# A change to a kernel

A Trainium2 kernel in raw Bass. Each change is traced through the code before it is run; then its result is given, and at the end why.

## The inputs

From the reference program:

~~~python
D_MODEL = 1024
BATCH = 1
SEQ = 256
DEPTH = 2
CHUNK = 64
N_A_LAYERS = DEPTH // 2
N_B_LAYERS = DEPTH - N_A_LAYERS
RWKV_HEAD = 64
RWKV_HEADS = D_MODEL // RWKV_HEAD
DECAY_LORA = 64
A_LORA = 64
GATE_LORA = 160
LNX_EPS = 64e-5
DA_HEAD_DIM = 64
DA_HEADS = D_MODEL // (2 * DA_HEAD_DIM)
DA_V_DIM = 2 * DA_HEAD_DIM
ROPE_DIM = DA_HEAD_DIM // 4
ROPE_THETA = 500000.0
Q_BLOCK = 128
SUBLN_EPS = 1e-5
D_FF = ((8 * D_MODEL + 3 * 256 - 1) // (3 * 256)) * 256
NORM_EPS = 1e-6
DEPTH_2 = 1
GRID_W = 64
CTX_LEN = 256
HG_DIM = 128
HG_WIDTH = D_MODEL // 2
HG_HEADS = HG_WIDTH // HG_DIM
MLP_WIDTH = D_MODEL - HG_WIDTH
MLP_HEADS = 4
MLP_DIM = MLP_WIDTH // MLP_HEADS
MLP_CHUNK = 128
SCAN_CHUNK = 32
MIX_WIDTH = HG_WIDTH + MLP_WIDTH
PROJ_WIDTH = 5 * HG_WIDTH + 2 * MLP_WIDTH
D_FF_2 = 2816
CONV_W = 3
EPS = 1e-6
_drawn_inputs = setup_inputs
def setup_inputs(seed=0):
    out = dict(first_inputs(seed))
    for name, value in second_inputs(seed + 1).items():
        if name != "x":
            out[name + "_2"] = value
    return out
def setup_inputs(seed=0):
    import zlib
    import numpy as np
    out = dict(_drawn_inputs(seed))
    spreads = {}
    factors = {'rw_w1': 3.411,
     'rw_w2': 3.428,
     'rw_lnx_w': 4.044,
     'kv_g': 3.62,
     'k_norm_g': 5.536,
     'da_q_norm_g': 5.339,
     'da_lam_q2': 3.422,
     'da_subln_g': 5.789,
     'ctx_2': 8.0,
     'c_ctx_2': 8.0,
     'b_ada_2': 3.47,
     'norm_mix_2': 2.689,
     'norm_ffn_2': 2.844,
     'hg_norm_2': 6.037,
     'sgu_norm_g_2': 4.995,
     'sgu_norm_b_2': 8.0,
     'b_spatial_2': 5.621,
     'conv_b_2': 8.0}
    for name, (base, spread) in spreads.items():
        noise = np.random.default_rng([zlib.crc32(name.encode()), seed]).standard_normal(out[name].shape)
        drawn = base * np.exp(spread * noise) if base else spread * noise
        out[name] = __import__('jax').numpy.asarray(drawn.astype(out[name].dtype))
    for name, factor in factors.items():
        out[name] = (out[name] * factor).astype(out[name].dtype)
    return out
~~~

## The kernel

This version passes the check below. Parts that the changes do not touch are left out, as marked.

~~~python
import concourse.bass as bass
from concourse import mybir
from contextlib import ExitStack
import math
import numpy as np
F32 = mybir.dt.float32
F32R = mybir.dt.float32r
I32 = mybir.dt.int32
ALU = mybir.AluOpType
ACT = mybir.ActivationFunctionType
AXX = mybir.AxisListType.X
P = 128
D = 1024
KT = D // P
S = 256
TT = S // P
CH = 64
FF = 2816
FT = FF // P
LEV = 7
# ... lines 21 to 24 left out
NORM_EPS = 1e-6
LNX_EPS = 64e-5
SUBLN_EPS = 1e-5
CHUNK = KT * 512
HALF = CHUNK // 2
RING = 5
SHARED = ("gu0", "gu2")
DVE_SHARE = 6
HIGHS = 3
NBANK = 8
PAIR_N = FT // 2
# ... lines 36 to 46 stand in the diff
    for name, n in table:
        out[name] = (at, n)
        at += n
    return out, at
COL_AT, NCOL = offsets(COLS)
CON_AT, NCON = offsets(CONS)
ROW_AT, NROW = offsets(ROWS)
W_AT, N_WIDE = offsets([("lora1", 1), ("lora2", 1), ("k", 2), ("r", 2), ("v", 2), ("o", 2), ("gu0", 11), ("kv", 4), ("aq", 2),
                        ("awo", 2), ("gu1", 11), ("ada", 12), ("in", 7), ("mo", 2), ("gu2", 11)])
IN_ORDER = (0, 1, 3, 2, 4, 5, 6)
# ... lines 57 to 91 left out
def build(nc, wide, down, x_t, ctx_t, cols, cons, rows, w_sp, out):
    with ExitStack() as ctx:
# ... lines 94 to 102 left out
        def sem(name):
            if name not in sems:
                sems[name] = ctx.enter_context(nc.semaphore(name))
            return sems[name]
# ... lines 107 to 120 left out
        def const(name, i=0, n=P):
            return con[:, CON_AT[name][0] + i:CON_AT[name][0] + i + n]
        def flat(t):
            return t[:, :, :].rearrange("p a b -> p (a b)")
        def piece(t, j):
            return flat(t)[:, 512 * j:512 * (j + 1)]
# ... lines 127 to 130 left out
        ident = const("ident")
# ... lines 132 to 137 left out
        def place(key, among=tuple(range(NBANK))):
            turn[among] = turn.get(among, -1) + 1
            place_at(key, among[turn[among] % len(among)])
        unit_end = {}
        mids = [0]
        def unit_mid(stage, i, half):
            mids[0] += 1
            unit_end[UNIT_NO[(stage, i, half)]] = ("unit_used", mids[0])
        def unit_job(stage, i, half, key):
            unit_end[UNIT_NO[(stage, i, half)]] = key
# ... lines 148 to 152 left out
        def plan_tokens(stage, c, keys):
            for key in keys:
                place(key)
            unit_mid(stage, c, 0)
            unit_job(stage, c, 1, keys[-1])
# ... lines 158 to 192 left out
        for pair in PAIRS:
# ... lines 194 to 203 left out
            for l in range(1, LEV):
                for what in ("y", "dx", "xt") if l < LEV - 1 else ("y", "dxt"):
                    for g in pair:
                        place((what, g, l))
            for what in ("q0", "sa0", "st", "q1", "sa1", "yt"):
                for g in pair:
                    place((what, g))
        for n in ("ymean", "yvar"):
            for j in range(4):
                place((n, j))
        plan_proj("o")
        place(("norm", 1))
        plan_ffn(0, lambda c: [("ada", c - 1)] if c >= 1 else (), (("ada", 10), ("ada", 11), ("norm", 2)))
        place(("norm", 3))
        plan_proj("ak")
        plan_proj("aq")
        for n in ("aksum", "aqsum"):
            for j in range(4):
                place((n, j))
        plan_tokens("av", 0, [("av", 0), ("av", 1)])
        for n in ("akrot", "aqrot"):
# ... lines 225 to 244 stand in the diff
                 [("cstate", d) for d in range(2)] if c == 7 else ())
        place(("norm", 5))
        def plan_in(d):
            if d in IN_TOKENS:
                plan_tokens("in", d, [("in", d, 0), ("in", d, 1)])
            else:
                for j in range(2):
                    place(("in", d, j))
                    unit_job("in", d, j, ("in", d, j))
        for d in range(4):
            plan_in(d)
        for t in range(TT):
            place(("diag", t))
# ... lines 258 to 277 left out
        def bank_of(key):
            return banks[jobs[key][0]]
        def wait_full(eng, key):
            b, use = jobs[key]
            eng.wait_ge(full[b], use + 1)
        def wait_freed(eng, key):
            b, use = jobs[key]
            eng.wait_ge(free[b], use + 1)
        def wait_unit(eng, u):
            end = unit_end[u]
            if end[0] == "unit_used":
                eng.wait_ge(sem("unit_used"), end[1])
# ... lines 290 to 296 left out
        class Lane:
            def __init__(self, eng, name):
                self.eng, self.sem, self.n = eng, sem(name), 0
            def go(self, ins):
                self.n += 1
                ins.then_inc(self.sem, 1)
            def settle(self):
                self.eng.wait_ge(self.sem, self.n)
            def step(self, ins):
                self.go(ins)
                self.settle()
        def spread(ap, shape):
            return ap.unsqueeze(1).to_broadcast(shape)
# ... lines 310 to 345 left out
        ak_t, aq_t, ao_t = buf[4], buf[6], buf[9]
        k_sq, q_sq, ao_sq = buf[7], buf[9], buf[3]
        av_tok = buf[5][:, :, :].rearrange("p (t a) b -> p t (a b)", t=TT)
        turn_t = buf[8]
        prob = buf[7][:, :, :].rearrange("p (w i q) n -> p w i (q n)", w=2, i=2)
        Q_COLS = [slice(0, P), slice(P, 3 * P)]
# ... lines 352 to 366 left out
        f_c = work[:, 0, :, :].rearrange("p (d t) n -> p d t n", d=2)
        v_c = work[:, 1, 0:2, :]
# ... lines 369 to 388 left out
        mx = tiny[:, 168:176].rearrange("p (w n) -> p w n", w=2)
        sums = tiny[:, 176:184].rearrange("p (w n) -> p w n", w=2)
# ... lines 391 to 397 left out
        ISS = CH ** -0.5
# ... lines 399 to 405 left out
        with nc.Block() as block:
# ... lines 407 to 432 left out
            def _(pe):
                mm = nc.tensor.matmul
                def open_bank(key):
                    b, use = jobs[key]
                    if use > 0:
                        pe.wait_ge(free[b], use)
                    return banks[b]
                def close(ins, key):
                    ins.then_inc(full[jobs[key][0]], 1)
                def arrived(stage, i, half):
                    u = UNIT_NO[(stage, i, half)]
                    pe.wait_ge(sem("unit_low"), u + 1)
                    if stage in SHARED:
                        pe.wait_ge(sem("unit_low_rest"), FT * SHARED.index(stage) + 2 * i + half + 1)
                    return unit_views(u)[1:]
                def split_mm(bank, lhs, rhs, start, stop):
                    (al, ah), (bl, bh) = lhs, rhs
                    mm(bank, ah, bh, start=start, stop=False)
                    mm(bank, ah, bl, start=False, stop=False)
                    return mm(bank, al, bh, start=False, stop=stop)
                def tile_of(name, kt, tok=slice(0, S)):
                    return low_of(name)[:, kt, tok], high_of(name)[:, kt, tok]
                def wait_part(name, kt):
                    pe.wait_ge(sem("part_low"), part_value(name, kt // 2))
# ... lines 457 to 477 left out
                def tokens(stage, i, keys, x, first, which=(0, 1)):
                    for half in which:
                        w = arrived(stage, i, half)
                        for t in range(TT):
                            bank = banks[jobs[keys[t]][0]] if half else open_bank(keys[t])
                            for k in range(KT // 2):
                                kt = KT // 2 * half + k
                                if first and t == 0:
                                    wait_part(x, kt)
                                last = split_mm(bank[:, :], tile_of(x, kt, slice(t * P, (t + 1) * P)), [z[:, k, :] for z in w],
                                                kt == 0, kt == KT - 1)
                            if half:
                                close(last, keys[t])
                        if not half:
                            last.then_inc(sem("unit_used"), 1)
# ... lines 493 to 510 left out
                def down_pair(n, c):
# ... lines 512 to 519 left out
                    last.then_inc(sem("unit_used"), 1)
# ... lines 521 to 564 left out
                sums_over("kksum", const("head_sum"), buf[1], lambda j: pe.wait_ge(sem("kk_sq"), 1))
# ... lines 566 to 577 left out
                for pair in PAIRS:
# ... lines 579 to 590 left out
                    if pair[0] == 0:
                        sums_over("bonus", const("head_sum"), a_t, lambda j: pe.wait_ge(sem("bonus_in"), 2 * j + 2))
# ... lines 593 to 601 left out
                    for g in pair:
                        nm = work[:, g % 2, 0, :]
                        pe.wait_ge(sem(f"nm_ready{g % 2}"), LEV * (g // 2) + 1)
# ... lines 605 to 608 left out
                    for l in range(1, LEV):
                        for g in pair:
                            nm, x, xt, y = (work[:, g % 2, i, :] for i in range(4))
                            pe.wait_ge(sem(f"nm_ready{g % 2}"), LEV * (g // 2) + l + 1)
# ... lines 613 to 639 left out
                    for what in ("q0", "sa0", "st", "q1", "sa1", "yt"):
                        for g in pair:
# ... lines 642 to 646 left out
                            if what == "sa0":
                                wait_freed(pe, ("q0", g))
                                wait_freed(pe, ("dxt", g, LEV - 1))
# ... lines 650 to 687 left out
                sums_over("yvar", const("head_sum"), y_sq, lambda j: pe.wait_ge(sem("y_sq"), j + 1))
                project("o", "y")
                norm(1)
                def ada_sum(c):
                    pe.wait_ge(sem("ada_read"), 2 * c + 2)
                    bank = open_bank(("ada", c))
# ... lines 694 to 697 left out
                    close(last, ("ada", c))
                def rest_of_context():
                    ada_sum(10)
                    ada_sum(11)
                    norm(2)
                feed_forward(0, lambda c: ada_sum(c - 1) if c >= 1 else None, rest_of_context)
                norm(3)
                project("ak", "hkv")
                project("aq", "hq")
                for i, name in enumerate(("aksum", "aqsum")):
                    sums_over(name, const("head_sum"), (k_sq, q_sq)[i], lambda j: pe.wait_ge(sem("head_sq"), 4 * i + j + 1))
                tokens("av", 0, [("av", 0), ("av", 1)], "hkv", False)
# ... lines 710 to 750 stand in the diff
                def context_states(c):
                    if c == 4:
                        pe.wait_ge(sem("ctx_log"), 1)
                        for d in range(2):
                            tri = const("score_mask", (0, 2)[d] * P)
                            for t in range(TT):
                                bank = open_bank(("csum", d, t))
                                other = t == d
                                last = mm(bank[:, :], tri, f_c[:, d, t, :], start=True, stop=not other)
                                if other:
                                    last = mm(bank[:, :], const("ones"), f_c[:, d, 1 - t, :], start=False, stop=True)
                                close(last, ("csum", d, t))
                    if c == 7:
                        pe.wait_ge(sem("ctx_k"), 1)
                        for d in range(2):
                            bank = open_bank(("cstate", d))
# ... lines 767 to 807 left out
                pe.wait_ge(sem("wgt_ready"), LEV + 1)
# ... lines 809 to 848 left out
            def _(eng):
# ... lines 850 to 852 left out
                def release(ins, key):
                    ins.then_inc(free[jobs[key][0]], 1)
                def split_to(n):
                    while done[0] < min(n, len(UNITS)):
# ... lines 857 to 861 left out
                        act_(hi, raw, ACT.Copy).then_inc(sem("unit_high"), 1)
                        done[0] += 1
                def ahead(stage, i, half):
                    split_to(UNIT_NO[(stage, i, half)] + HIGHS + 1)
                def part_of(name, j):
                    eng.wait_ge(sem("part_raw"), part_value(name, j))
                    act_(piece(high_of(name), j), piece(value_of(name), j), ACT.Copy).then_inc(sem("part_high"), 1)
# ... lines 869 to 871 left out
                def square(n, src, j):
                    act_(piece(NORM_SQ[n], j), piece(src, j), ACT.Square).then_inc(sem("norm_sq"), 1)
                def root(n):
                    wait_full(eng, ("norm", n))
                    act_(rstd[:, :], bank_of(("norm", n))[:, 0:S], ACT.Ln, scale=1.0 / D, bias=eps_norm).then_inc(free[jobs[("norm", n)][0]], 1)
                    wait_freed(eng, ("norm", n))
                    act_(rstd[:, :], rstd[:, :], ACT.Exp, scale=-0.5).then_inc(sem("norm_root"), 1)
# ... lines 879 to 887 left out
                def tokens_out(stage, c, keys, dst):
                    ahead(stage, c, 0)
                    for t in range(TT):
                        wait_full(eng, keys[t])
                        release(act_(dst(t), bank_of(keys[t])[:, :], ACT.Copy), keys[t])
                    ahead(stage, c, 1)
                def rsqrt_of(jobs_out, n, eps, signal):
# ... lines 895 to 897 left out
                    for key, dst in jobs_out:
                        wait_freed(eng, key)
                        act_(dst, dst, ACT.Exp, scale=-0.5).then_inc(sem(signal), 1)
                def gate_high(n, f):
                    wait_freed(eng, ("gu", n, f))
                    wait_act_slot(eng, n, f)
                    act_(act_high(f), act_value(f), ACT.Copy).then_inc(sem("act_high"), 1)
# ... lines 905 to 932 left out
                for i in range(2):
                    eng.dma_start(flat(lora_out[i]), lora2[i]).then_inc(sem("lora2_in"), 16)
# ... lines 935 to 959 left out
                act_(flat(buf[1]), flat(kk_t), ACT.Square).then_inc(sem("kk_sq"), 1)
# ... lines 961 to 969 left out
                for j in range(4):
                    act_(piece(buf[1], j), piece(buf[1], j), ACT.Exp, scale=-0.5).then_inc(sem("kk_root"), 1)
# ... lines 972 to 974 left out
                act_(flat(w_t), flat(w_t), ACT.Exp, scale=-DECAY_SCALE).then_inc(sem("decay_a"), 1)
                act_(send, send, ACT.Exp, scale=-DECAY_SCALE).then_inc(sem("decay_s"), 1)
                act_(grow_t, cum_t, ACT.Exp, scale=-DECAY_SCALE).then_inc(sem("decay_r"), 1)
                eng.wait_ge(sem("decay_r"), 1)
                act_(cum_t, cum_t, ACT.Exp, scale=DECAY_SCALE).then_inc(sem("decay_bk"), 1)
# ... lines 980 to 1010 left out
                for j in range(4):
                    eng.wait_ge(sem("y_centered"), j + 1)
                    act_(piece(y_sq, j), piece(y_t, j), ACT.Square).then_inc(sem("y_sq"), 1)
# ... lines 1014 to 1037 left out
                for name, dst, sq in (("ak", ak_t, k_sq), ("aq", aq_t, q_sq)):
                    for j in range(5):
                        if j < 4:
                            wait_full(eng, (name, j))
                            release(act_(piece(dst, j), bank_of((name, j))[:, :], ACT.Copy), (name, j))
                            ahead(name, j // 2, j % 2)
                        if j:
                            wait_freed(eng, (name, j - 1))
                            act_(piece(sq, j - 1), piece(dst, j - 1), ACT.Square).then_inc(sem("head_sq"), 1)
                rsqrt_of([((name, j), piece(sq, j)) for name, sq in (("aksum", k_sq), ("aqsum", q_sq)) for j in range(4)],
                         CH, eps_norm, "head_root")
                for c in range(2):
                    tokens_out("av", c, [("av", 2 * c), ("av", 2 * c + 1)], lambda t: av_tok[:, t, 512 * c:512 * (c + 1)])
                eng.wait_ge(sem("lam_in"), 1)
                act_(lam_t, lam_t, ACT.Exp).then_inc(sem("lam_exp"), 1)
                def square_heads(j):
                    wait_freed(eng, ("ao", 2 * j))
                    wait_freed(eng, ("ao", 2 * j + 1))
                    act_(piece(ao_sq, j), piece(ao_t, j), ACT.Square).then_inc(sem("ao_sq"), 1)
                def root_heads(j):
                    rsqrt_of([(("aosum", j), piece(ao_sq, j))], P, eps_sub, "ao_root")
# ... lines 1059 to 1085 stand in the diff
                part_of("ao", 3)
                project_resid("awo", 4)
                parts("ffn1")
                def context_gates(c):
                    if c == 1:
                        for d in range(2):
                            for t in range(TT):
                                wait_freed(eng, ("ctx", d, t))
                        act_(ck, cf, ACT.Sigmoid, scale=-1.0).then_inc(sem("gate_k"), 1)
                        eng.wait_ge(sem("gate_abs"), 1)
                        own.step(act_(c_log, c_log, ACT.Exp, scale=-1.0))
                        act_(c_log, c_log, ACT.Ln, bias=one_col).then_inc(sem("gate_log1p"), 1)
                    if c == 4:
                        for d in range(2):
                            for t in range(TT):
                                wait_full(eng, ("csum", d, 1))
                                release(act_(f_c[:, d, t, :], bank_of(("csum", d, t))[:, :], ACT.Exp), ("csum", d, t))
# ... lines 1103 to 1126 left out
                act_(x_log, x_log, ACT.Ln, bias=one_col).then_inc(sem("gate_log1p"), 1)
                act_(xk, xf, ACT.Sigmoid, scale=-1.0).then_inc(sem("gate_k"), 1)
# ... lines 1129 to 1133 left out
                def level_exp(l):
# ... lines 1135 to 1140 left out
                    for i, z in enumerate((suf_t, pre_t)):
                        act_(halves_all(wgt[l % 2], b)[i], halves_all(z, b)[i], ACT.Exp).then_inc(sem("wgt_exp"), 1)
# ... lines 1143 to 1156 left out
                eng.wait_ge(sem("sums_ready"), LEV + 2)
                act_(qd_t[:, 0:4, :], pre_t[:, 0:4, :], ACT.Exp).then_inc(sem("qd_exp"), 1)
                act_(qd_t[:, 4:8, :], suf_t[:, 4:8, :], ACT.Exp).then_inc(sem("qd_exp"), 1)
# ... lines 1160 to 1170 left out
                for j in range(2):
                    wait_freed(eng, ("go", j))
# ... lines 1173 to 1183 left out
                for f in range(FT):
# ... lines 1185 to 1188 left out
                    act_(grid(f)[:, 1:5, 1:65], bank_of(key)[:, S:2 * S].rearrange("p (r c) -> p r c", c=64), ACT.Copy).then_inc(sem("grid_in"), 1)
                    if f >= 4:
                        wait_freed(eng, ("gu", 2, f - 4))
                    act_(gate_tmp(f), bank_of(key)[:, S:2 * S], ACT.Identity, scale=pcol("conv_w", 9 * f + TAPS.index((1, 1))),
                         bias=pcol("conv_b", f)).then_inc(sem("tap_in"), 1)
# ... lines 1194 to 1206 left out
            def _(pool):
# ... lines 1208 to 1226 left out
                            nc.gpsimd.tensor_tensor(nm, scores[g % 2][:, :, 0:P], spread(const("right_left", l * P), [P, 4, P]),
                                                    ALU.mult).then_inc(sem(f"nm_ready{g % 2}"), 1)
# ... lines 1229 to 1260 left out
                add = nc.gpsimd.tensor_tensor
                pool.wait_ge(sem("sums_ready"), 1)
                for l in range(LEV + 1):
# ... lines 1264 to 1273 left out
                    add(sl, sl, sr[:, :, 0:1].to_broadcast([P, n, b]), ALU.add).then_inc(sem("sums_ready"), 1)
                    pool.wait_ge(sem("sums_ready"), l + 2)
                for j in range(2):
                    wait_full(pool, ("go", j))
# ... lines 1278 to 1287 left out
            def _(eng):
# ... lines 1289 to 1291 left out
                def release(ins, key):
                    ins.then_inc(free[jobs[key][0]], 1)
# ... lines 1294 to 1302 left out
                def ahead(stage, i, half):
                    split_to(UNIT_NO[(stage, i, half)] + HIGHS + 1)
                def low_piece(name, j):
                    eng.wait_ge(sem("part_high"), part_value(name, j))
                    v.tensor_tensor(piece(low_of(name), j), piece(value_of(name), j), piece(high_of(name), j).bitcast(F32), ALU.subtract).then_inc(sem("part_low"), 1)
# ... lines 1308 to 1310 left out
                def emit(ins, kt):
                    if kt % 2:
                        ins.then_inc(sem("part_raw"), 1)
# ... lines 1314 to 1331 left out
                def down_resid(n, add):
                    for cb in range(KT):
                        key = ("dn", n, cb // 2)
                        wait_full(eng, key)
                        ins = add(cb, bank_of(key)[:, cb % 2 * S:(cb % 2 + 1) * S])
# ... lines 1337 to 1398 left out
                for kt in range(KT):
                    ins = v.tensor_scalar(kk_t[:, kt, :], k_t[:, kt, :], pcol("k_k", kt), None, ALU.mult)
                    own.go(ins) if kt < KT - 1 else ins.then_inc(sem("kk_ready"), 1)
# ... lines 1402 to 1426 left out
                v.tensor_tensor(flat(w_t), cum_t, flat(w_t), ALU.subtract).then_inc(sem("cum_ready"), 1)
                ahead("r", 0, 1)
                ahead("r", 1, 0)
                for j in range(4):
                    eng.wait_ge(sem("kk_root"), j + 1)
                    v.tensor_tensor(piece(kk_t, j), piece(kk_t, j), piece(buf[1], j), ALU.mult).then_inc(sem("kk_unit"), 1)
# ... lines 1433 to 1447 left out
                v.scalar_tensor_tensor(flat(kk_t), flat(kk_t), -1.0, flat(w_t), ALU.mult, ALU.mult).then_inc(sem("tilde_ready"), 1)
                eng.wait_ge(sem("decay_bk"), 1)
                v.tensor_tensor(flat(b_t), flat(b_t), cum_t, ALU.mult).then_inc(sem("tilde_ready"), 1)
                eng.wait_ge(sem("bonus_in"), 8)
                v.tensor_tensor(flat(k_t), flat(k_t), cum_t, ALU.mult).then_inc(sem("tilde_ready"), 1)
                ahead("v", 1, 0)
                eng.wait_ge(sem("decay_r"), 1)
                v.tensor_tensor(flat(r_t), flat(r_t), grow_t, ALU.mult).then_inc(sem("tilde_ready"), 1)
# ... lines 1456 to 1459 left out
                for pair in PAIRS:
# ... lines 1461 to 1466 left out
                            release(v.tensor_tensor(scores[g % 2][:, j, :], bank_of(key)[:, :], const("score_mask", 0, 512), ALU.mult), key)
                    for g in pair:
                        nm, x, xt, y = (work[:, g % 2, i, :].rearrange("p (j n) -> p j n", j=4) for i in range(4))
                        eng.wait_ge(sem(f"nm_ready{g % 2}"), LEV * (g // 2) + 1)
                        v.tensor_tensor(x, nm, spread(ident, [P, 4, P]), ALU.add).then_inc(sem("x_ready"), 1)
# ... lines 1472 to 1508 left out
                for j in range(4):
# ... lines 1510 to 1517 left out
                    v.tensor_tensor(piece(y_t, j), piece(y_t, j), piece(g_t, j), ALU.mult).then_inc(sem("part_raw"), 1)
# ... lines 1519 to 1522 left out
                def modulation(n):
# ... lines 1524 to 1530 left out
                    both = range(2 if c < 4 else 1)
                    for k in range(KT // 2):
                        kt = KT // 2 * half + k
                        for which in both:
                            s_ = silu_c[:, kt, which:which + 1]
                            if kt == 0:
                                ins = v.tensor_scalar(acc[:, which, :], ada_w(half)[:, k, :], s_, None, ALU.mult)
                            else:
                                ins = v.scalar_tensor_tensor(acc[:, which, :], ada_w(half)[:, k, :], s_, acc[:, which, :], ALU.mult, ALU.add)
                            if k == KT // 2 - 1 and which == both[-1]:
                                ins.then_inc(sem("ada_read"), 1)
# ... lines 1542 to 1587 left out
                lam4 = prow("lam").rearrange("p (a b n) -> p a b n", a=2, b=2)
                own.step(v.tensor_tensor(lam_tmp, lam4[:, :, 0, :], lam4[:, :, 1, :], ALU.mult))
                v.tensor_reduce(lam_t, lam_tmp, AXX, ALU.add).then_inc(sem("lam_in"), 1)
                own.go(v.tensor_scalar(sub_col, pcol("subln"), 1.0 - LAM_INIT, None, ALU.mult))
                for name in ("ak", "aq"):
                    for j in range(4):
                        ahead(name, j // 2, j % 2)
                def head_norm(i):
                    z, rs = (ak_t, aq_t)[i], (k_sq, q_sq)[i]
                    eng.wait_ge(sem("head_root"), 4 * i + 4)
# ... lines 1598 to 1622 stand in the diff
                def attend_scores(h):
# ... lines 1624 to 1641 stand in the diff
                    for qt in range(2):
                        p0 = prob[:, h % 2, 0, Q_COLS[qt]]
                        own.go(v.tensor_scalar(p0, p0, sums[:, h % 2, 2 * qt:2 * qt + 1], None, ALU.mult))
                    own.settle()
                    for qt in range(2):
                        p0, p1 = (prob[:, h % 2, i, Q_COLS[qt]] for i in range(2))
                        v.scalar_tensor_tensor(p0, p1, sums[:, h % 2, 2 * qt + 1:2 * qt + 2], p0, ALU.mult, ALU.add)\
                            .then_inc(sem("prob_ready"), 1)
# ... lines 1650 to 1677 stand in the diff
                    c = f // 2 if f % 2 else -1
                    if c == 0:
                        for d in range(2):
                            for t in range(TT):
                                wait_freed(eng, ("ctx", d, t))
                                wait_full(eng, ("ctx", 2, t))
                        v.scalar_tensor_tensor(c_log, cf, -1.0, cf, ALU.mult, ALU.max).then_inc(sem("gate_abs"), 1)
                    if c == 2:
                        eng.wait_ge(sem("gate_log1p"), 1)
                        eng.wait_ge(sem("gate_k"), 1)
                        v.scalar_tensor_tensor(cf, cf, 0.0, c_log, ALU.min, ALU.subtract).then_inc(sem("ctx_log"), 1)
                    if c == 6:
                        for d in range(2):
                            for t in range(TT):
# ... lines 1692 to 1719 left out
                v.tensor_tensor(qd_t[:, 0:4, :], k_x[:, 0:4, :], k_x[:, 4:8, :], ALU.add).then_inc(sem("diag_ready"), 1)
                q_v = lambda b: q_x.rearrange("p h (n r b) -> p (h n) r b", r=2, b=b)
                def level_weights(l):
                    b = 1 << l
                    eng.wait_ge(sem("wgt_exp"), 2 * l + 2)
                    for d in range(2):
# ... lines 1726 to 1729 left out
                        ins = v.tensor_tensor(wr, wr, right, ALU.mult)
                        own.go(ins) if d == 0 else ins.then_inc(sem("wgt_ready"), 1)
                def take_scores(l):
                    for t in range(TT):
                        for d in range(2):
# ... lines 1735 to 1738 left out
                            mask = const("left_right" if d == 0 else "right_left", l * P)
# ... lines 1740 to 1774 left out
                v.tensor_scalar(bna[:, :, 1:2], bna[:, :, 1:2], NORM_EPS, None, ALU.add).then_inc(sem("vv_var"), 1)
# ... lines 1776 to 1783 left out
                v.tensor_tensor(vv_x, vv_x, spread(prow("sgu_b"), [P, TT, 512]), ALU.add).then_inc(sem("vv_ready"), 1)
# ... lines 1785 to 1792 left out
                for j in range(2):
                    key = ("z", j)
                    wait_full(eng, key)
                    for i in range(2):
                        h = 2 * j + i
                        dst = mix_t[:, HG + h, :].rearrange("p (t n) -> p t n", t=TT)
                        ins = v.tensor_tensor(dst, bank_of(key)[:, i * S:(i + 1) * S].rearrange("p (t n) -> p t n", t=TT),
# ... lines 1800 to 1806 left out
                for j in range(4):
# ... lines 1808 to 1810 left out
                    for i in range(2):
                        kt = 2 * j + i
                        ins = v.scalar_tensor_tensor(resid[:, kt, :], bank_of(key)[:, i * S:(i + 1) * S], ada[:, 16 + kt, 0:1], resid[:, kt, :],
# ... lines 1814 to 1820 left out
                for f in range(FT):
# ... lines 1822 to 1825 left out
                    for n, (i, j) in enumerate(TAPS):
# ... lines 1827 to 1829 left out
                        ins = v.scalar_tensor_tensor(acc, view, pcol("conv_w", 9 * f + n), acc, ALU.mult, ALU.add)
                        own.step(ins) if n < 8 else ins.then_inc(sem("conv_done"), 1)
# ... lines 1832 to 1842 left out
def constants():
    z = {}
    i, j = np.arange(P)[:, None], np.arange(P)[None, :]
    z["ident"] = i == j
    lv = [((i >> (l + 1)) == (j >> (l + 1))) & ((i >> l) & 1 == 1) & ((j >> l) & 1 == 0) for l in range(LEV)]
    z["right_left"] = np.concatenate(lv, 1)
    z["left_right"] = np.concatenate([m.T for m in lv], 1)
    z["score_mask"] = np.concatenate([i > j, i <= j, i < j, i <= j], 1)
    z["head_sum"] = i // CH == j // CH
    z["ones"] = np.ones((P, P))
    rope, half = CH // 4, CH // 8
    ci, cj = i % CH, j % CH
    swap = np.zeros((P, P), np.float32)
    swap[(i // CH == j // CH) & (cj < half) & (ci == cj + half)] = -1.0
    swap[(i // CH == j // CH) & (cj >= half) & (cj < rope) & (ci == cj - half)] = 1.0
    z["rope_swap"] = swap
    inv = np.power(np.float32(500000.0), -np.arange(0, rope, 2, dtype=np.float32) / np.float32(rope)).astype(np.float32)
    ang = (np.arange(S, dtype=np.float32)[:, None] * inv[None, :]).astype(np.float32)
    cos, sin = np.ones((P, S), np.float32), np.zeros((P, S), np.float32)
    for c in range(P):
# ... lines 1863 to 1871 stand in the diff
    v = v.reshape(-1, v.shape[-1] // P, P)
    return v.transpose(2, 0, 1).reshape(P, -1)
def wide_chunks(w):
    w = np.asarray(w)
    n = w.shape[1] // 512
    return w.reshape(KT, P, n, 512).transpose(2, 1, 0, 3).reshape(n, P, CHUNK)
def pair_chunks(w):
    w = np.asarray(w).reshape(KT, P, 2, FT // 2, 2, P)
    return w.transpose(3, 1, 0, 4, 2, 5).reshape(FT // 2, P, CHUNK)
def down_chunks(w):
    w = np.asarray(w).reshape(PAIR_N, 2, P, D)
    return w.transpose(0, 2, 1, 3).reshape(PAIR_N, P, 2 * D)
def layout(x):
    g = {k: np.asarray(v) for k, v in x.items()}
    lora1 = np.zeros((1, P, CHUNK), np.float32)
    l1 = np.concatenate([g["rw_w1"][0], g["rw_a1"][0], g["rw_g1"][0]], 1)
# ... lines 1888 to 1925 left out
~~~

## The check

Each version is built for the chip and then run in the instruction-level simulator with its race detector on. The run must end, and the outputs must be finite and agree with the reference within bounds. A version can fail by a data race, a semaphore race, a deadlock, NaN or inf, wrong values, a read of memory that it has not written, or a refusal by the build. The simulator fills memory that was never written with NaN and refuses most reads of bytes that still belong to an earlier tile. The race detector takes semaphore waits and drains, with what follows from them, as order. Queue order serves between TensorE's matmuls and transposes, except in the row-tile case below; on another engine it does not order a compute instruction's write after an earlier compute instruction's read, whatever the distance. It also counts as data races, when nothing orders them, two engines on one PSUM bank and 32-partition quadrant, reads included; two matmuls from different row tiles of one tiling mode into one bank and quadrant; and two Pool instructions in which different Q7 cores both read or both write the same 16 partitions, the cores being counted from each operand's start partition. A wait on an engine's compute instruction covers its earlier compute instructions. Most reads of SBUF or PSUM bytes last written under another tensor's name are refused, padding included.

## Change 1, to the kernel above

~~~diff
--- before.py
+++ after.py
@@ -36,11 +36,22 @@
 LAG = 2
 ACTS = 8
 FFN_BANKS = (4, 5, 6, 7)
+HEAD_BANKS = (0, 1, 2, 3)
+VALUE_BANKS = (4, 5)
+CTX_BANKS = (6, 7)
+HEADS = 8
+CTX_PIECES = [(d, half, t) for d in range(3) for half in range(2) for t in range(TT)]
+CTX_TAKEN = (0, 2, 3, 5, 6, 8, 9, 10, 11)
+MASKED = -1e30
+def ctx_pieces(h):
+    return CTX_PIECES[CTX_TAKEN[h]:CTX_TAKEN[h + 1]]
+def ctx_units(h):
+    return [(d, half) for d, half, t in ctx_pieces(h) if t == TT - 1]
 COLS = [("g_mix0", 8), ("g_mix1", 8), ("g_ffn0", 8), ("g_ffn1", 8), ("mu", 48), ("w0", 8), ("a0", 8),
         ("k_k", 8), ("k_a", 8), ("r_k", 8), ("lnx_w", 8), ("lnx_b", 8), ("kv_g", 8), ("norm_mix", 8),
         ("norm_ffn", 8), ("norm_final", 8), ("k_norm", 1), ("q_norm", 1), ("subln", 1), ("hg_norm", 4),
         ("conv_b", FT), ("conv_w", 9 * FT), ("b_ada", 48), ("c", 16)]
-CONS = [("ident", P), ("ones", P), ("head_sum", P), ("right_left", LEV * P), ("left_right", LEV * P), ("score_mask", 4 * P), ("rope_swap", P), ("cos", S), ("sin", S), ("chunk_mask", 3 * P)]
+CONS = [("ident", P), ("ones", P), ("head_sum", P), ("right_left", LEV * P), ("left_right", LEV * P), ("score_mask", 4 * P), ("rope_swap", P), ("cos", S), ("sin", S)]
 ROWS = [("sgu_g", 512), ("sgu_b", 512), ("b_spatial", 512), ("lam", 256)]
 def offsets(table):
     at, out = 0, {}
@@ -225,20 +236,26 @@
             for j in range(4):
                 place((n, j))
         plan_tokens("av", 1, [("av", 2), ("av", 3)])
-        for h in range(8):
-            place(("s", h, 0))
-            place(("s", h, 1))
-            if h % 2 == 0 and h < 6:
-                plan_tokens("ctx", h // 2, [("ctx", h // 2, 0), ("ctx", h // 2, 1)])
-            if h >= 1:
-                place(("pt", h - 1))
-                place(("ao", h - 1))
-            if h in (4, 6):
-                place(("aosum", h // 2 - 2))
-        place(("pt", 7))
-        place(("ao", 7))
-        for j in (2, 3):
-            place(("aosum", j))
+        def plan_ctx(pieces):
+            for d, half, t in pieces:
+                if half == 0:
+                    place(("ctx", d, t), CTX_BANKS)
+                if t == TT - 1:
+                    unit_job("ctx", d, 1, ("ctx", d, 1)) if half else unit_mid("ctx", d, 0)
+        for h in range(2):
+            for i in range(2):
+                place(("s", h, i), HEAD_BANKS)
+        for h in range(HEADS):
+            place(("pt", h), VALUE_BANKS)
+            if h + 2 < HEADS:
+                for i in range(2):
+                    place(("s", h + 2, i), HEAD_BANKS)
+            plan_ctx(ctx_pieces(h))
+            place(("ao", h), VALUE_BANKS)
+            if h % 2 and h >= 3:
+                place(("aosum", (h - 3) // 2), VALUE_BANKS)
+        plan_ctx(CTX_PIECES[CTX_TAKEN[HEADS]:])
+        place(("aosum", 3), VALUE_BANKS)
         plan_proj("awo")
         place(("norm", 4))
         plan_ffn(1, lambda c: [("csum", d, t) for d in range(2) for t in range(TT)] if c == 4 else
@@ -710,41 +727,58 @@
                 for i, name in enumerate(("akrot", "aqrot")):
                     sums_over(name, const("rope_swap"), (ak_t, aq_t)[i], lambda j: pe.wait_ge(sem("head_normed"), i + 1))
                 tokens("av", 1, [("av", 2), ("av", 3)], "hkv", False)
-                def values(h):
+                def scores_of(h):
+                    for i in range(2):
+                        bank = open_bank(("s", h, i))
+                        o = i * CH
+                        for qt in range(2):
+                            last = mm(bank[:, Q_COLS[qt]], aq_t[o:o + CH, h, qt * P:(qt + 1) * P], ak_t[o:o + CH, h, 0:(qt + 1) * P], start=True, stop=True)
+                        close(last, ("s", h, i))
+                def turn_probs(h):
                     pe.wait_ge(sem("prob_ready"), 2 * h + 2)
                     bank = open_bank(("pt", h))
-                    p_ = prob[:, h % 2]
                     for i in range(3):
-                        last = nc.tensor.transpose(bank[:, i * P:(i + 1) * P], p_[:, 0, i * P:(i + 1) * P], ident)
+                        last = nc.tensor.transpose(bank[:, i * P:(i + 1) * P], prob[:, h % 2, 0, i * P:(i + 1) * P], ident)
                     close(last, ("pt", h))
+                def values(h):
                     wait_freed(pe, ("pt", h))
                     bank = open_bank(("ao", h))
                     t_ = prob_t[:, h % 2, :]
                     mm(bank[:, 0:S], av_tok[:, 0, h * P:(h + 1) * P], t_[:, 0:S], start=True, stop=False)
                     close(mm(bank[:, P:S], av_tok[:, 1, h * P:(h + 1) * P], t_[:, S:S + P], start=False, stop=True), ("ao", h))
+                def context(pieces):
+                    for d, half, t in pieces:
+                        w = arrived("ctx", d, half)
+                        key = ("ctx", d, t)
+                        bank = bank_of(key) if half else open_bank(key)
+                        for k in range(KT // 2):
+                            kt = KT // 2 * half + k
+                            wait_part("hc", kt)
+                            last = split_mm(bank[:, :], tile_of("hc", kt, slice(t * P, (t + 1) * P)), [z[:, k, :] for z in w], kt == 0, kt == KT - 1)
+                        if half:
+                            close(last, key)
+                        elif t == TT - 1:
+                            last.then_inc(sem("unit_used"), 1)
                 def sum_heads(j):
                     pe.wait_ge(sem("ao_sq"), j + 1)
                     bank = open_bank(("aosum", j))
                     close(mm(bank[:, :], const("ones"), piece(ao_sq, j), start=True, stop=True), ("aosum", j))
+                pe.wait_ge(sem("roped"), 2)
+                scores_of(0)
+                scores_of(1)
                 for i in range(4):
                     wait_freed(pe, ("av", i))
-                pe.wait_ge(sem("roped"), 2)
-                for h in range(8):
-                    for i in range(2):
-                        bank = open_bank(("s", h, i))
-                        o = i * CH
-                        for qt in range(2):
-                            last = mm(bank[:, Q_COLS[qt]], aq_t[o:o + CH, h, qt * P:(qt + 1) * P],
-                                      ak_t[o:o + CH, h, 0:(qt + 1) * P], start=True, stop=True)
-                        close(last, ("s", h, i))
-                    if h < 6:
-                        tokens("ctx", h // 2, [("ctx", h // 2, 0), ("ctx", h // 2, 1)], "hc", h < 2, (h % 2,))
-                    if h >= 1:
-                        values(h - 1)
-                    if h in (4, 6):
-                        sum_heads(h // 2 - 2)
-                values(7)
-                sum_heads(2)
+                for h in range(HEADS):
+                    turn_probs(h)
+                    if h + 2 < HEADS:
+                        if h % 2 == 0:
+                            pe.wait_ge(sem("roped"), (h + 2) // 2 + 2)
+                        scores_of(h + 2)
+                    context(ctx_pieces(h))
+                    values(h)
+                    if h % 2 and h >= 3:
+                        sum_heads((h - 3) // 2)
+                context(CTX_PIECES[CTX_TAKEN[HEADS]:])
                 sum_heads(3)
                 project("awo", "ao")
                 norm(4)
@@ -1059,27 +1093,40 @@
                 def move_pt(h):
                     wait_full(eng, ("pt", h))
                     release(act_(prob_t[:, h % 2, 0:3 * P], bank_of(("pt", h))[:, 0:3 * P], ACT.Copy), ("pt", h))
-                for h in range(8):
-                    for qt in range(2):
-                        eng.wait_ge(sem("max_ready"), 2 * h + qt + 1)
-                        for i in range(2):
-                            p_ = prob[:, h % 2, i, Q_COLS[qt]]
-                            act_(p_, p_, ACT.Exp, bias=mx[:, h % 2, 2 * qt + i:2 * qt + i + 1],
-                                 accum_out=sums[:, h % 2, 2 * qt + i:2 * qt + i + 1]).then_inc(sem("exp_done"), 1)
-                    if h < 6:
-                        d = h // 2
-                        ahead("ctx", d, 0) if h % 2 == 0 else \
-                            tokens_out("ctx", d, [("ctx", d, 0), ("ctx", d, 1)], lambda t: v_c[:, t, :] if d == 2 else f_c[:, d, t, :])
-                    if h >= 1:
-                        move_pt(h - 1)
-                    if h in (3, 5, 7):
-                        square_heads((h - 3) // 2)
-                    if h in (4, 6):
-                        root_heads(h // 2 - 2)
-                move_pt(7)
-                root_heads(2)
-                part_of("ao", 0)
-                part_of("ao", 1)
+                def exps(h):
+                    eng.wait_ge(sem("max_ready"), h + 1)
+                    if h >= 2:
+                        wait_full(eng, ("pt", h - 2))
+                    for i in range(2):
+                        key = ("s", h, i)
+                        for qt in range(2):
+                            n = 2 * qt + i
+                            ins = act_(prob[:, h % 2, i, Q_COLS[qt]], bank_of(key)[:, Q_COLS[qt]], ACT.Exp, scale=ISS,
+                                       bias=mx[:, h % 2, n:n + 1], accum_out=sums[:, h % 2, n:n + 1])
+                            release(ins, key) if qt else own.go(ins)
+                def context_out(pieces):
+                    for d, half, t in pieces:
+                        if half:
+                            key = ("ctx", d, t)
+                            wait_full(eng, key)
+                            release(act_(v_c[:, t, :] if d == 2 else f_c[:, d, t, :], bank_of(key)[:, :], ACT.Copy), key)
+                        if t == TT - 1:
+                            ahead("ctx", d, half)
+                exps(0)
+                exps(1)
+                for h in range(HEADS):
+                    move_pt(h)
+                    if h + 2 < HEADS:
+                        exps(h + 2)
+                    context_out(ctx_pieces(h))
+                    if h % 2 == 0:
+                        if h >= 4:
+                            part_of("ao", (h - 4) // 2)
+                        if h >= 2:
+                            square_heads((h - 2) // 2)
+                    elif h >= 3:
+                        root_heads((h - 3) // 2)
+                context_out(CTX_PIECES[CTX_TAKEN[HEADS]:])
                 square_heads(3)
                 part_of("ao", 2)
                 root_heads(3)
@@ -1598,25 +1645,33 @@
                     v.scalar_tensor_tensor(flat(z), flat(z), pcol(("k_norm", "q_norm")[i]), flat(rs), ALU.mult, ALU.mult)\
                         .then_inc(sem("head_normed"), 1)
                     eng.wait_ge(sem("head_normed"), i + 1)
-                def rope(i):
-                    z, name = (ak_t, aq_t)[i], ("akrot", "aqrot")[i]
+                def rope_turned(i, j):
+                    key = (("akrot", "aqrot")[i], j)
+                    wait_full(eng, key)
+                    release(v.tensor_tensor(turn_t[:, 2 * j:2 * j + 2, :], bank_of(key)[:, :].rearrange("p (a n) -> p a n", a=2),
+                                            spread(const("sin", 0, S), [P, 2, S]), ALU.mult), key)
+                def rope_keys():
                     for j in range(4):
-                        key = (name, j)
-                        wait_full(eng, key)
-                        release(v.tensor_tensor(turn_t[:, 2 * j:2 * j + 2, :], bank_of(key)[:, :].rearrange("p (a n) -> p a n", a=2),
-                                                spread(const("sin", 0, S), [P, 2, S]), ALU.mult), key)
-                    own.step(v.tensor_tensor(z[:, :, :], z[:, :, :], spread(const("cos", 0, S), [P, KT, S]), ALU.mult))
+                        rope_turned(0, j)
+                    own.step(v.tensor_tensor(ak_t[:, :, :], ak_t[:, :, :], spread(const("cos", 0, S), [P, KT, S]), ALU.mult))
                     for j in range(4):
-                        wait_freed(eng, (name, j))
-                    v.tensor_tensor(flat(z), flat(z), flat(turn_t), ALU.add).then_inc(sem("roped"), 1)
-                    eng.wait_ge(sem("roped"), i + 1)
+                        wait_freed(eng, ("akrot", j))
+                    v.tensor_tensor(flat(ak_t), flat(ak_t), flat(turn_t), ALU.add).then_inc(sem("roped"), 1)
+                    eng.wait_ge(sem("roped"), 1)
+                def rope_queries(j):
+                    z = aq_t[:, 2 * j:2 * j + 2, :]
+                    rope_turned(1, j)
+                    own.step(v.tensor_tensor(z, z, spread(const("cos", 0, S), [P, 2, S]), ALU.mult))
+                    wait_freed(eng, ("aqrot", j))
+                    v.tensor_tensor(piece(aq_t, j), piece(aq_t, j), piece(turn_t, j), ALU.add).then_inc(sem("roped"), 1)
                 head_norm(0)
                 head_norm(1)
                 ahead("av", 0, 0)
                 ahead("av", 0, 1)
-                rope(0)
+                rope_keys()
                 ahead("av", 1, 0)
-                rope(1)
+                for j in range(4):
+                    rope_queries(j)
                 ahead("av", 1, 1)
                 eng.wait_ge(sem("lam_exp"), 1)
                 own.step(v.tensor_scalar(neg_lam, lam_t[:, 1:2], lam_t[:, 0:1], -LAM_INIT, ALU.subtract, ALU.add))
@@ -1624,18 +1679,15 @@
                     for i in range(2):
                         key = ("s", h, i)
                         wait_full(eng, key)
-                        if h >= 2:
-                            wait_full(eng, ("pt", h - 2))
-                        release(v.scalar_tensor_tensor(prob[:, h % 2, i, 0:3 * P], bank_of(key)[:, 0:3 * P], ISS,
-                                                       const("chunk_mask", 0, 3 * P), ALU.mult, ALU.add), key)
+                        own.step(v.memset(bank_of(key)[0:CH, :].rearrange("p (a n) -> p a n", n=2 * P)[:, :, CH:P], MASKED))
+                        for qt in range(2):
+                            n = 2 * qt + i
+                            own.go(v.tensor_reduce(mx[:, h % 2, n:n + 1], bank_of(key)[:, Q_COLS[qt]], AXX, ALU.max))
+                    own.settle()
+                    v.tensor_scalar(mx[:, h % 2, :], mx[:, h % 2, :], -ISS, None, ALU.mult).then_inc(sem("max_ready"), 1)
+                def attend_probs(h):
                     for i in range(2):
                         wait_freed(eng, ("s", h, i))
-                    for qt in range(2):
-                        own.go(v.tensor_reduce(mx[:, h % 2, 2 * qt:2 * qt + 2], prob[:, h % 2, :, Q_COLS[qt]], AXX, ALU.max))
-                    own.settle()
-                    v.tensor_scalar(mx[:, h % 2, :], mx[:, h % 2, :], -1.0, None, ALU.mult).then_inc(sem("max_ready"), 2)
-                def attend_probs(h):
-                    eng.wait_ge(sem("exp_done"), 4 * h + 4)
                     own.step(v.reciprocal(sums[:, h % 2, :], sums[:, h % 2, :]))
                     odd = sums[:, h % 2, :].rearrange("p (q i) -> p q i", i=2)[:, :, 1:2]
                     own.step(v.tensor_scalar(odd, odd, neg_lam, None, ALU.mult))
@@ -1650,28 +1702,32 @@
                 def attend_out(h):
                     wait_full(eng, ("ao", h))
                     release(v.tensor_copy(ao_t[:, h, :], bank_of(("ao", h))[:, 0:S]), ("ao", h))
-                for h in range(8):
-                    attend_scores(h)
-                    if h >= 1:
-                        attend_probs(h - 1)
-                    if h < 6:
-                        ahead("ctx", h // 2, h % 2)
-                    if h >= 2:
-                        attend_out(h - 2)
                 def scale_heads(j):
                     eng.wait_ge(sem("ao_root"), j + 1)
                     for kt in (2 * j, 2 * j + 1):
                         emit(v.scalar_tensor_tensor(ao_t[:, kt, :], ao_t[:, kt, :], sub_col, ao_sq[:, kt, :], ALU.mult, ALU.mult), kt)
-                attend_probs(7)
-                attend_out(6)
-                scale_heads(0)
-                scale_heads(1)
+                attend_scores(0)
+                attend_scores(1)
+                for h in range(HEADS):
+                    attend_probs(h)
+                    if h >= 1:
+                        attend_out(h - 1)
+                    if h + 2 < HEADS:
+                        attend_scores(h + 2)
+                    if h % 2 == 0 and h >= 4:
+                        scale_heads((h - 4) // 2)
+                    if h % 2 and h >= 5:
+                        low_piece("ao", (h - 5) // 2)
+                    if h >= 1:
+                        for d, half in ctx_units(h - 1):
+                            ahead("ctx", d, half)
                 attend_out(7)
-                low_piece("ao", 0)
                 scale_heads(2)
-                low_piece("ao", 1)
+                for d, half in ctx_units(HEADS - 1):
+                    ahead("ctx", d, half)
+                low_piece("ao", 2)
                 scale_heads(3)
-                low_piece("ao", 2)
+                ahead("ctx", 2, 1)
                 low_piece("ao", 3)
                 add_resid("awo")
                 def side1(f):
@@ -1863,9 +1919,6 @@
         if c % CH < rope:
             cos[c], sin[c] = np.cos(ang[:, c % half]), np.sin(ang[:, c % half])
     z["cos"], z["sin"] = cos, sin
-    mask = np.zeros((P, 3 * P), np.float32)
-    mask[0:CH, CH:P] = mask[0:CH, 2 * P + CH:3 * P] = -1e30
-    z["chunk_mask"] = mask
     return np.ascontiguousarray(np.concatenate([np.asarray(z[n], np.float32) for n, _ in CONS], 1))
 def by_channel(v):
     v = np.asarray(v)
~~~

### Trace

1. Hunks in order.
 - Tables: HEAD_BANKS 0–3, VALUE_BANKS 4–5, CTX_BANKS 6–7, CTX_PIECES, CTX_TAKEN; `chunk_mask` leaves CONS.
 - Bank plan: s, pt, ctx, ao, aosum placed in a new order and in bank subsets.
 - TensorE: scores two heads ahead, context in pieces, `roped` waits of 2 to 5.
 - ScalarE: `exps` reads scores from PSUM, frees s banks, writes `prob` and `sums`; ao parts come earlier.
 - VectorE: query rope by pieces; a PSUM memset replaces the additive mask; `mx` reduced from PSUM; `exp_done` gone; scale_heads, low_piece, ahead reordered.
 - constants: mask array removed.

2. Mask geometry. The old mask hit rows 0:64, columns 64:128 and 320:384. The new view is `rearrange("p (a n) -> p a n", n=2 * P)[:, :, CH:P]` on a 512-column bank: columns 64:128 and 256+64:256+128 = 320:384. They are the same. The writes are fp32 into PSUM by VectorE, legal by the Trainium skill's PSUM page. Exp gets 0.125·(-1e30) plus the bias and gives 0. Columns 384:512 are never read. Closed.

3. Does VectorE's memset or reduce share a bank with ScalarE or TensorE? `attend_scores(h)` waits full for s(h,i). `own.step(v.memset(...))` waits before the reduces; `own.settle()` waits for them before the `-ISS` multiply. Its `max_ready` reaches h+1, which `exps(h)` awaits. The bank is freed only by `release(ins, key) if qt`, after the qt 0 activation. TensorE opens s(h+2,i) on that bank after the free. The chain is TensorE, VectorE, ScalarE, TensorE. Heads 0 and 1 use banks 0,1 and 2,3; head 2 returns to 0,1. i=0 and i=1, the two row tiles, have separate banks. Closed by the free wait in open_bank.

4. Reuse of `mx`, `sums`, `prob`. `attend_probs(h)` waits freed on both s keys, covering all four activations of head h, including the two that only increment own. `attend_scores(h+2)` follows it, so `mx` is overwritten after its reads. `exps(h+2)` waits `max_ready` h+3 and full of pt(h), which depends on `prob_ready` 2h+2; that covers VectorE's reads of p1 and sums and TensorE's transposes. On the first trip prob lies over k_sq in buf[7]: `head_norm(0)` read it before `max_ready` 1. Exp writes all 384 columns of each i. The removed `exp_done` waits are replaced by those freed waits.

5. Rope. For query j, `rope_turned(1, j)` waits full on aqrot j, so TensorE's read of piece j is over before the cos multiply. The multiply is stepped, the turned write is awaited by `wait_freed`, then the add raises `roped` to j+2. TensorE waits 2 for heads 0,1 and (h+2)//2+2 at h = 0,2,4, that is 3,4,5 for heads 2–3, 4–5, 6–7. The key add is awaited before `turn_t` is reused. Closed exactly.

6. Plan against TensorE order. Plan: s0, s1, then pt h, s h+2, ctx pieces, ao h, aosum; TensorE runs turn_probs, scores_of, context, values, sum_heads in the same order. aosum 0,1,2 at h=3,5,7 and 3 at the end on both sides. Matches.

7. Value banks. Sequence: pt0..pt3 on 4, ao0..ao3 on 5, aosum0 4, pt4 5, ao4 4, pt5 5, ao5 4, aosum1 5, pt6 4, ao6 5, pt7 4, ao7 5, aosum2 4, aosum3 5. Could pt4 block? It needs ao3 freed, by `attend_out(3)` at VectorE h=4, directly after `attend_probs(4)`, which needs only exps(4) from ScalarE h=2. ao4 needs aosum0 freed by `root_heads(0)` at ScalarE h=3. pt6 needs ao5 freed at VectorE h=6; ao6 needs `root_heads(1)` at h=5; ao7 needs `attend_out(6)` at h=7; aosum3 needs `attend_out(7)`. No cycle.

8. Context pieces. Index is 4d+2half+t. Heads take {0,1},{2},{3,4},{5},{6,7},{8},{9},{10}, then 11. ctx(0,0) opens bank 6 at piece 0 and closes at piece 2; ctx(1,0) opens bank 6 at piece 4 in head 2, after ScalarE frees it in `context_out` of head 1. t=1 does the same on bank 7. Each accumulation has its own bank, so one start does not clear the other's bits. `unit_used` rises after (d,0,t=1), as `unit_mid` plans. Every (d,half) is complete when its t=1 piece is.

9. Unit supply. Taking ahead to cover its unit plus HIGHS, `ahead("av",1,1)` covers ctx (0,0),(0,1),(1,0). VectorE h=1 runs ahead(0,0), supplying (1,1) for head 4; h=3 ahead(0,1) supplies (2,0) for head 5; h=4 ahead(1,0) supplies (2,1) for head 7. Each waits at most for an already reachable piece: at h=1, context(0) precedes values(0), and the latter was already awaited by `attend_out(0)`. ScalarE calls the same units after its exps. ctx_units(7) is empty; the last `ahead("ctx",2,1)` follows piece 11, which TensorE reaches without VectorE's later work. The body of split_to is partly left out.

10. ao parts. square_heads(0) at ScalarE h=2 waits ao 0,1, freed by VectorE h=2. root_heads(0) at h=3 feeds scale_heads(0) at VectorE h=4, which feeds part_of(ao,0) at ScalarE h=4 and low_piece at VectorE h=5. For j=1: h=4, 5, 6, 6, 7. For j=2: square at h=6, root at h=7, scale after attend_out(7), part_of after square_heads(3). j=3 follows. part_raw, part_high and part_low rise in piece order. No cycle.

11. Do the earlier ao high and low writes hit data still read? Before, they followed all of TensorE's context reads; now ao piece 0 is written while ctx pieces with d=1 and 2 still read high and low of `hc`. Those assignments (high_of, low_of) are in left-out lines. If ao shared them with hc, this would be a race; nothing printed shows such sharing. This stays the open risk.

12. prob_t slot h%2 is overwritten by `move_pt(h)` after pt(h) is full; values(h-2) is earlier on TensorE, whose matmuls complete in order by the Trainium skill's TensorE page. av_tok is awaited by `wait_freed(pe, ("av", i))` before values(0). The v_c/f_c selection by d is unchanged.

13. Weighing: waits, counts, banks and mask agree. The riskiest new printed access is ScalarE's PSUM read after VectorE's memset, closed by `eng.wait_ge(sem("max_ready"), h + 1)`. The unseen ao/hc buffer placement leaves some chance of a data race. The forecast is a pass.

Verdict before the run: it passes the check (chance of passing: 77 in 100).

### Result

The version passed the check. It also gave the right result on a Trainium2 chip.

## Why change 1 passed

A near version failed with a data race:

~~~text
PsumBankConflict: PSUM bank conflict (core 0): PE WRITE(bank0) and the earlier PE WRITE(bank0) both use PSUM bank 0, partitions 0-31, and nothing orders them: the earlier instruction is PE instruction #3897 and engine PE is only synchronized with PE instructions through #3872. PSUM collision: two Tensor Engine matmuls from different row tiles (stationary operands at SBUF partitions 0 and 64, tiling mode 64x128) write the same PSUM bank quadrant (partitions 0-127 and 0-127) without ordering. The PE array runs different row tiles of one tiling mode concurrently; on trn2 this is NRT error 1004 (PSUM_COLLISION) at 4 or more fp32 columns per matmul and silently wrong sums at 1-2 columns.
[cut]
~~~

From that version to this one (the hunks that bear on the fault; 3 others are left out):

~~~diff
--- before.py
+++ after.py
@@ -729,11 +729,10 @@
                 tokens("av", 1, [("av", 2), ("av", 3)], "hkv", False)
                 def scores_of(h):
-                    for qt in range(2):
-                        bank = open_bank(("s", h, qt))
-                        n = (qt + 1) * P
-                        for i in range(2):
-                            o = i * CH
-                            last = mm(bank[:, i * n:(i + 1) * n], aq_t[o:o + CH, h, qt * P:(qt + 1) * P], ak_t[o:o + CH, h, 0:n], start=True, stop=True)
-                        close(last, ("s", h, qt))
+                    for i in range(2):
+                        bank = open_bank(("s", h, i))
+                        o = i * CH
+                        for qt in range(2):
+                            last = mm(bank[:, Q_COLS[qt]], aq_t[o:o + CH, h, qt * P:(qt + 1) * P], ak_t[o:o + CH, h, 0:(qt + 1) * P], start=True, stop=True)
+                        close(last, ("s", h, i))
                 def turn_probs(h):
                     pe.wait_ge(sem("prob_ready"), 2 * h + 2)
~~~

The easiest place to break was the score matmuls. With `o = i * CH`, the stationary operands `aq_t[o:o + CH, ...]` start at partitions 0 and 64, so the two values of `i` are different row tiles.

`bank = open_bank(("s", h, i))` gives each row tile its own bank. Both `qt` matmuls in a bank share a row tile, so queue order suffices. Heads 0 and 1 take banks 0,1 and 2,3, and head 2 reopens 0 and 1 only after ScalarE frees them.

The near version opened a bank per `qt` and ran `for i in range(2)` inside it. Both row tiles then wrote one bank, in adjacent columns `i * n:(i + 1) * n`, with no wait between them. The message reports this shape: two PE writes to bank 0, "stationary operands at SBUF partitions 0 and 64, tiling mode 64x128". Of the two writes it numbers only the earlier one, #3897, so the pair is likely the `i = 0` and `i = 1` matmuls of one `("s", h, qt)` bank.

The deciding rule is in the message and in the Trainium skill's PSUM page: different row tiles of one tiling mode may not write one bank and quadrant unordered. Disjoint columns do not help.

The VectorE memset and the ScalarE read of the same bank are ordered by `max_ready`.

The trace in hindsight. The forecast was right. Step 3 decided it: it placed `i=0` and `i=1`, "the two row tiles", in separate banks, which is exactly what the near version lacked, though it gave the point one short sentence. It also followed each bank through TensorE, VectorE, ScalarE and back. Recounting the mask columns, `roped` waits, value banks and context pieces finds no error there. Step 11 is false on one point: it says that pieces with d=1 may still be read while `ao` piece 0 is written. `part_of("ao", 0)` runs at ScalarE h=4 after `context_out(ctx_pieces(4))`, which waits full on both `("ctx", 1, t)` keys, and `low_piece("ao", 0)` waits on that part, so only the d=2 pieces can still be reading `hc`.

Step 9 rested on left-out lines, the body of `split_to` and the unit order. Step 11 left open whether the `ao` high and low buffers overlap those of `hc`; the pass shows that the checker met no unordered access there, while the placement itself stays unprinted.

To carry over. When score matmuls whose operands start at partitions 0 and 64 are regrouped, check that each PSUM bank receives only one row tile or that a wait or an explicit drain separates the two; disjoint columns in one bank are not enough.
